# A change to a kernel

A Trainium2 kernel in raw Bass. Each change is traced through the code before it is run; then its result is given, and at the end why.

## The inputs

From the reference program:

~~~python
D_MODEL = 2048
BATCH = 1
SEQ = 256
DEPTH = 2
CHUNK = 64
QBLOCK = 128
N_MIXERS = 2
N_SB_LAYERS = (DEPTH + 1) // 2
N_ML_LAYERS = DEPTH // 2
EPS = 1e-6
SB_HEADS = 16
SB_HEAD_DIM = D_MODEL // SB_HEADS
SB_WIDTH = SB_HEADS * SB_HEAD_DIM
ML_HEADS = 8
ML_QK_DIM = (D_MODEL // 2) // ML_HEADS
ML_V_DIM = D_MODEL // ML_HEADS
ML_QK_WIDTH = ML_HEADS * ML_QK_DIM
ML_V_WIDTH = ML_HEADS * ML_V_DIM
ML_IN_WIDTH = 2 * ML_QK_WIDTH + 2 * ML_V_WIDTH + 2 * ML_HEADS
N_GROUPS = 4
EXPERTS_PER_GROUP = 8
N_EXPERTS = N_GROUPS * EXPERTS_PER_GROUP
TOP_K = 2
EXPERT_FF = D_MODEL // 8
kernel_name = "hybrid_stickbreaking_mlstm_hmoe"
_drawn_inputs = setup_inputs
def setup_inputs(seed: int = 0) -> dict:
    key = jax.random.key(seed)
    ks = jax.random.split(key, 20)
    f32 = jnp.float32
    nrm = lambda k, shape, scale: jax.random.normal(k, shape, f32) * scale
    x = nrm(ks[0], (BATCH, SEQ, D_MODEL), 1.0)
    norm_mix = 1.0 + nrm(ks[1], (DEPTH, D_MODEL), 0.01)
    norm_ffn = 1.0 + nrm(ks[2], (DEPTH, D_MODEL), 0.01)
    norm_final = 1.0 + nrm(ks[3], (D_MODEL,), 0.01)
    sb_w_in = nrm(ks[4], (N_SB_LAYERS, D_MODEL, 3 * SB_WIDTH), D_MODEL ** -0.5)
    sb_w_out = nrm(ks[5], (N_SB_LAYERS, SB_WIDTH, D_MODEL), SB_WIDTH ** -0.5)
    ml_w_in = nrm(ks[6], (N_ML_LAYERS, D_MODEL, ML_IN_WIDTH), D_MODEL ** -0.5)
    ml_b_i = nrm(ks[7], (N_ML_LAYERS, ML_HEADS), 0.1)
    ml_b_f = jnp.linspace(3.0, 6.0, ML_HEADS, dtype=f32)[None, :] + nrm(ks[8], (N_ML_LAYERS, ML_HEADS), 0.1)
    ml_g_head = 1.0 + nrm(ks[9], (N_ML_LAYERS, ML_V_WIDTH), 0.01)
    ml_w_out = nrm(ks[10], (N_ML_LAYERS, ML_V_WIDTH, D_MODEL), ML_V_WIDTH ** -0.5)
    moe_w_group = nrm(ks[11], (DEPTH, D_MODEL, N_GROUPS), D_MODEL ** -0.5)
    moe_b_group = nrm(ks[12], (DEPTH, N_GROUPS), 0.01)
    moe_w_expert = nrm(ks[13], (DEPTH, D_MODEL, N_EXPERTS), D_MODEL ** -0.5)
    moe_b_expert = nrm(ks[14], (DEPTH, N_EXPERTS), 0.01)
    moe_w1 = nrm(ks[15], (DEPTH, N_EXPERTS, D_MODEL, EXPERT_FF), D_MODEL ** -0.5)
    moe_w3 = nrm(ks[16], (DEPTH, N_EXPERTS, D_MODEL, EXPERT_FF), D_MODEL ** -0.5)
    moe_w2 = nrm(ks[17], (DEPTH, N_EXPERTS, EXPERT_FF, D_MODEL), EXPERT_FF ** -0.5)
    return {"x": x, "norm_mix": norm_mix, "norm_ffn": norm_ffn, "norm_final": norm_final,
            "sb_w_in": sb_w_in, "sb_w_out": sb_w_out,
            "ml_w_in": ml_w_in, "ml_b_i": ml_b_i, "ml_b_f": ml_b_f, "ml_g_head": ml_g_head,
            "ml_w_out": ml_w_out,
            "moe_w_group": moe_w_group, "moe_b_group": moe_b_group,
            "moe_w_expert": moe_w_expert, "moe_b_expert": moe_b_expert,
            "moe_w1": moe_w1, "moe_w3": moe_w3, "moe_w2": moe_w2}
def setup_inputs(seed=0):
    import zlib
    import numpy as np
    out = dict(_drawn_inputs(seed))
    spreads = {}
    factors = {'norm_final': 34.599,
     'ml_b_i': 64.0,
     'ml_g_head': 13.208,
     'moe_b_group': 2.768,
     'moe_b_expert': 2.706}
    for name, (base, spread) in spreads.items():
        noise = np.random.default_rng([zlib.crc32(name.encode()), seed]).standard_normal(out[name].shape)
        drawn = base * np.exp(spread * noise) if base else spread * noise
        out[name] = __import__('jax').numpy.asarray(drawn.astype(out[name].dtype))
    for name, factor in factors.items():
        out[name] = (out[name] * factor).astype(out[name].dtype)
    return out
~~~

## The kernel

This version passes the check below. Parts that the changes do not touch are left out, as marked.

~~~python
from contextlib import ExitStack
import numpy as np
import concourse.bass as bass
from concourse import mybir
F32 = mybir.dt.float32
F32R = mybir.dt.float32r
I32 = mybir.dt.int32
ALU = mybir.AluOpType
ACT = mybir.ActivationFunctionType
AX = mybir.AxisListType.X
P = 128
D = 2048
T = 256
TB = T // P
KT = D // P
EPS = 1e-6
SB_HEADS, SB_DH = 16, 128
# ... lines 18 to 20 left out
FF = D // 8
# ... lines 22 to 25 left out
HILO = 3
SLOT = 2048
# ... lines 28 to 30 left out
CSLOT = 4
TRI = 384
CLAMP = 40.0
SBG = 4
MLG = 2
NGROUP = 4
GATE_M = 5 * ML_HEADS
# ... lines 38 to 41 left out
BANKS = ["T0", "T1", "A0", "A1", "G0", "G1", "S0", "S1"]
ARENA = 5920
# ... lines 44 to 50 left out
MIX_SLOTS = 12 * NGROUP + 16
# ... lines 52 to 55 left out
            (38, "suffix", 2), (42, "suffix", 3), (50, "out", 2), (54, "out", 3)]
FIRST_STEPS = [(1 + n, "squares", n) for n in range(8)] + [(13, "rstd", 0), (27, "row", 0)]
ROUTER_STEPS = [(66, "turn", 0), (74, "turn", 1), (82, "logits", 0), (90, "logits", 1), (104, "turn", 2),
# ... lines 59 to 64 stand in the diff
def schedule(steps, slots, ends, scale=1.0, more=(), split_from=2):
    found = [(8 * (j - 2), 0, "split", j) for j in range(split_from, slots)]
    found += [(int(at * scale), 1 + n / 100, name, k) for n, (at, name, k) in enumerate(steps)]
    found += [(at, 0.5, "chunk", c) for c, at in enumerate(ends)]
    found += [(at, 2, name, k) for at, name, k in more]
    return [(at, name, k) for at, _, name, k in sorted(found)]
TURN_BANKS = (("T0", "T1", "A0", "A1", "S0", "S1", "T0", "T1"), ("T0", "T1", "A0", "A1", "T0", "T1", "S0", "S1"))
GROUP_ENDS = (32, 64, 96)
FIRST_X_ENDS = (40, 64, 96)
# ... lines 74 to 82 stand in the diff
    first = {}
    def phase(name, **n):
        first[name] = dict(total)
        for k, v in n.items():
            for b in BANKS:
                if b == k or b[0] == k:
                    total[b] += v
    phase("scales", S=1)
    for layer in (0, 1):
        phase(("norm_mix", layer), T=2, A=1, S=1)
# ... lines 93 to 99 stand in the diff
        phase(("gather", layer), G=2)
        phase(("moe", layer), G=5 * NQUAD - 2, A=2 * NQUAD, T=2 * NQUAD, S=4 * NQUAD)
    return first
def build(nc, x_in, norm_mix, norm_ffn, norm_final, sb_w_in, sb_w_out, ml_w_in, ml_b_i, ml_b_f,
          ml_g_head, ml_w_out, moe_w_group, moe_b_group, moe_w_expert, moe_b_expert,
          moe_w1, moe_w3, moe_w2, out):
    first_use = bank_uses()
    ctx = ExitStack()
    with ctx:
        place = [(nc.sbuf_base + 63) // 64 * 64]
        def at(name, offset, shape, dt=F32):
            return nc.alloc_sbuf_tensor_at(name, shape, dt, offset=offset)
        def sb(name, shape, dt=F32):
            size = 4 * int(np.prod(shape[1:]))
            offset = place[0]
            place[0] += (size + 63) // 64 * 64
            return at(name, offset, shape, dt)
        def sem(name):
            return ctx.enter_context(nc.semaphore(name))
        KB = 1024
        x = sb("x", [P, TB, D])
        expert_scale = sb("expert_scale", [P, 2, KT])
        scales = sb("scales", [P, 5, KT])
        ident = sb("ident", [P, P])
        before = sb("before", [P, P])
        ones = sb("ones", [P, P])
        fold = sb("fold", [P, CAP])
        iota = sb("iota", [P, CAP])
        thresholds = sb("thresholds", [1, T // CAP - 1])
        router_w = sb("router_w", [P, KT, ROUTER])
        router_b = sb("router_b", [P, ROUTER])
        gate_hi = sb("gate_hi", [P, KT * 2 * ML_HEADS], F32R)
        gate_lo = sb("gate_lo", [P, KT * 2 * ML_HEADS], F32R)
        gate_b = sb("gate_b", [ML_HEADS, 2])
        sumsq_c = sb("sumsq_c", [P, TB, XC])
        sumsq = sb("sumsq", [P, TB])
        mean_eps = sb("mean_eps", [P, TB])
        rstd = sb("rstd", [P, TB])
        neg_rstd = sb("neg_rstd", [P, TB])
        newton = sb("newton", [P, TB])
        extra_f = sb("extra_f", [1, 1])
        extra_i = sb("extra_i", [1, 1], I32)
        count_max = sb("count_max", [1, 1])
        count_lt = sb("count_lt", [1, T // CAP - 1])
        rows_at = place[0]
        h = sb("h", [P, TB, D])
        o_hi = at("o_hi", rows_at, [P, KT, T], F32R)
# ... lines 147 to 152 stand in the diff
        place[0] += (RING - 1) * 8 * KB
        ring = at("ring", ring_at, [P, RING, SLOT])
        last_scale = ring[:, 12, :]
        w_hi = at("w_hi", ring_at + 3 * 8 * KB, [P, HILO, SLOT], F32R)
        w_lo = at("w_lo", ring_at + 6 * 8 * KB, [P, HILO, SLOT], F32R)
        o_lo = at("o_lo", ring_at + 9 * 8 * KB, [P, KT, T], F32R)
        arena_three = at("arena_three", ring_at + 11 * 8 * KB, [P, 4096])
        arena = sb("arena", [P, ARENA])
        turned_slots = at("turned_slots", turned_at, [P, PLACES - RING, SLOT])
# ... lines 162 to 166 left out
        class Region:
            def __init__(self, whole):
                self.whole, self.at = whole, 0
            def __call__(self, *shape):
                n = int(np.prod(shape))
                view = self.whole[:, self.at:self.at + n]
                self.at += n
                assert self.at <= self.whole.shape[1], self.at
# ... lines 175 to 177 left out
        rstd_row = arena[:, ARENA - T:]
# ... lines 179 to 181 left out
        qT, kT = r(SBG, T), r(SBG, T)
# ... lines 183 to 197 left out
        qkT = r(MLG, 2, T)
# ... lines 199 to 201 left out
        r.at = at_rows + 7 * T
# ... lines 203 to 205 left out
        r.at = at_rows
# ... lines 207 to 219 left out
        r.at = SLOT + KT * P + 2 * COLS
# ... lines 221 to 228 left out
        psum = {b: ctx.enter_context(nc.psum_tensor(f"psum_{b}", [P, 512], F32)) for b in BANKS}
        filled = {b: sem(f"filled_{b}") for b in BANKS}
        emptied = {b: sem(f"emptied_{b}") for b in BANKS}
# ... lines 232 to 236 left out
        split_read = sem("split_read")
# ... lines 238 to 270 left out
        gate_log = sem("gate_log")
        gate_rows = sem("gate_rows")
        gate_exp = sem("gate_exp")
# ... lines 274 to 279 stand in the diff
        gated_ready = sem("gated_ready")
        group_shift = sem("group_shift")
        group_exp = sem("group_exp")
# ... lines 283 to 291 left out
        over = [{n: sem(f"over_{n}_{layer}") for n in (
            "slots", "rows_filled", "rows", "spread_filled", "spread", "w_loaded", "w_used", "acc",
            "turned", "exp", "hid", "y", "scattered", "done")} for layer in (0, 1)]
        out_ready = sem("out_ready")
        out_stored = sem("out_stored")
        block = ctx.enter_context(nc.Block())
# ... lines 298 to 308 stand in the diff
        def value_chunk(layer):
# ... lines 310 to 316 stand in the diff
            return bank, chunk_filled(layer, i, c, b), psum[bank][:, :], v_raw[:, b, :]
        def mix_slot(layer, i, j):
            return i * 12 + (layer * MIX_SLOTS + j)
        def slot_place(j):
            return (j + 2) % RAW
        def split_was_read(layer, i, j):
            if j < 0:
                i, j = i - 1, j + 12
            if isinstance(i, int) and i == NGROUP:
                c, n = OUT_ORDER[j]
# ... lines 327 to 336 stand in the diff
            former = layer * -(-(MIX_SLOTS - j % RAW) // RAW)
            act.wait_ge(raw_loaded[j % RAW], i * (16 * 12 // RAW) + 16 * (former + j // RAW + 1))
            if not (isinstance(i, int) and i == 0 and j < HILO):
                act.wait_ge(*split_was_read(layer, i, j - HILO))
            act.copy(w_hi[:, slot_place(j), :], ring[:, slot_place(j), :]).then_inc(hi_made, 1)
        def split_lo(dve, layer, i, j):
            dve.wait_ge(hi_made, mix_slot(layer, i, j) + 1)
            dve.tensor_tensor(w_lo[:, slot_place(j), :], ring[:, slot_place(j), :], w_hi[:, slot_place(j), :].bitcast(F32),
                              ALU.subtract).then_inc(lo_made, 1)
        def half_slot(tensor, j, half):
            return tensor[:, slot_place(j), half * (SLOT // 2):(half + 1) * (SLOT // 2)]
        def half_lo(eng, j, half):
            return eng.tensor_tensor(half_slot(w_lo, j, half), half_slot(ring, j, half),
                                     half_slot(w_hi, j, half).bitcast(F32), ALU.subtract)
        def first_slot_hi(act, half):
            act.wait_ge(raw_loaded[0] if half else first_half_loaded, 16)
            act.copy(half_slot(w_hi, 0, half), half_slot(ring, 0, half)).then_inc(hi_made if half else first_half_hi, 1)
# ... lines 354 to 356 left out
        def overflow_passes(eng, layer, expert, after=None):
# ... lines 358 to 377 left out
        def w13_tile(i, q, k):
            j = 4 * q + 2 * (k // 8)
            one, three = places_of(i)[j], places_of(i)[j + 1]
# ... lines 381 to 387 left out
        def _(sp_eng):
            def mix_stream(layer, i, slots=range(12)):
                w = (ml_w_in if layer else sb_w_in)[0].rearrange("(k p) n -> p k n", p=P)
                for j in slots:
# ... lines 392 to 396 left out
                    if layer and c == 0:
                        part, k8 = j // 2, 8 * (j % 2)
                        dst = ring[:, slot_place(j), :].rearrange("p (k n) -> p k n", k=8)
                        src = w[:, k8:k8 + 8, bass.ds(i * FF + part * ML_HEADS * ML_DQ, FF)]
                    else:
                        dst = ring[:, slot_place(j), :].rearrange("p (k n) -> p k n", k=4)
                        src = w[:, k0:k0 + 4, bass.ds(i * COLS + c * D, COLS)]
                    sp_eng.dma_start(dst, src).then_inc(raw_loaded[j % RAW], 16)
            def out_stream(layer):
                w = (ml_w_out if layer else sb_w_out)[0].rearrange("(k p) n -> p k n", p=P)
                for j, (c, n) in enumerate(OUT_ORDER):
                    sp_eng.wait_ge(lo_made, mix_slot(layer, NGROUP, j) + (1 - RAW))
# ... lines 409 to 412 left out
                    if j in AT_ATTENDED:
                        sp_eng.wait_ge(filled["T1"], first_use["mix", layer]["T1"] + (3 if layer else 2) * NGROUP)
# ... lines 415 to 421 left out
            def moe_load(layer, i, j):
                n = places_of(i)[j]
                dst = place_view(n)
# ... lines 425 to 428 left out
                elif isinstance(i, int) and i == NQUAD - 1 and j >= 5 * QUAD:
                    dc, k0 = 2 + (j - 5 * QUAD) // 2, 2 * (i * QUAD + 2 * (j % 2))
                    dst = dst[:, 0, :].rearrange("p (k n) -> p k n", k=4)
                    src = moe_w2[layer].rearrange("e (k p) n -> p (e k) n", p=P)[:, k0:k0 + 4, dc * COLS:(dc + 1) * COLS]
                else:
# ... lines 434 to 436 left out
                    dst = dst.rearrange("p s (k n) -> p s k n", k=2)
                sp_eng.dma_start(dst, src).then_inc(slot_loaded[n], 16)
            def first_two_quads(layer):
# ... lines 440 to 443 left out
                for m, j in enumerate((8, 9, 16)):
                    sp_eng.wait_ge(lo_made, mix_slot(layer, NGROUP, last + m) + 1)
                    load(0, j)
                for m, j in enumerate((12, 6, 10)):
                    sp_eng.wait_ge(*split_was_read(layer, NGROUP, last + m))
# ... lines 449 to 534 left out
        def _(pool):
# ... lines 536 to 597 left out
            for hd in range(ML_HEADS):
                pool.wait_ge(decay_exp, hd + 1)
                keep_causal(diagonals(decay[:, hd, :]), False).then_inc(decay_masked, 1)
            pool.wait_ge(filled["G1"], first_use["moe", 1]["G1"] + 10)
            pool.dma_start(last_scale[:, :], norm_final.partition_broadcast(P)).then_inc(last_scale_loaded, 16)
        @block.tensor
        def _(pe):
            def claim(b, n):
                if not (isinstance(n, int) and n == 0):
                    pe.wait_ge(emptied[b], n)
            def mm(dst, lhsT, rhs, start, stop):
                return pe.matmul(dst, lhsT, rhs, start=start, stop=stop, skip_group_check=True)
# ... lines 610 to 615 left out
            def turn_x(layer, units):
                for u in units:
                    if layer == 0:
                        pe.wait_ge(x_loaded[u // 2], 16)
                    if layer:
                        for b in range(TB):
                            pe.wait_ge(emptied[f"S{b}"], first_use["moe", 0][f"S{b}"] + 4 * (NQUAD - 1) + u // 2 + 1)
# ... lines 623 to 637 left out
            def router_step(layer, step, c):
                base = first_use["norm_ffn", layer]
                if step == "turn one":
# ... lines 641 to 647 left out
                    last.then_inc(filled[f"A{b}"], 1)
                    return
                if step == "logits one":
                    b = c
                    pe.wait_ge(emptied[f"A{b}"], base[f"A{b}"] + XC)
# ... lines 653 to 665 left out
                else:
# ... lines 667 to 669 left out
                    for n in range(2):
                        pe.wait_ge(emptied[f"A{n}"], base[f"A{n}"] + c + 1)
# ... lines 672 to 675 left out
            def gates_logits():
# ... lines 677 to 679 left out
                dst = psum["T0"][0:GATE_M, 0:T]
# ... lines 681 to 687 left out
            def gates_turn():
# ... lines 689 to 691 left out
                claim("T1", base["T1"])
# ... lines 693 to 698 left out
            def gates_spread(hd):
                bank = ("A0", "A1")[hd % 2]
                if hd == 0:
                    pe.wait_ge(ones_set, 1)
                claim(bank, first_use["gates", 1][bank] + hd // 2)
                mm(psum[bank][:, 0:T], selector[:, hd, :], g_m, True, True).then_inc(filled[bank], 1)
            def three(dst, rows, b, k, w, first, last_one):
                hi, lo = rows
                t = slice(b * P, (b + 1) * P)
                mm(dst, hi[:, k, t], w_hi[:, w[0], w[1]], first, False)
                mm(dst, hi[:, k, t], w_lo[:, w[0], w[1]], False, False)
                return mm(dst, lo[:, k, t], w_hi[:, w[0], w[1]], False, last_one)
            def three_turned(dst, k, w, first, last_one):
                mm(dst, w_hi[:, w[0], w[1]], xT_hi[:, k, :], first, False)
                mm(dst, w_hi[:, w[0], w[1]], xT_lo[:, k, :], False, False)
                return mm(dst, w_lo[:, w[0], w[1]], xT_hi[:, k, :], False, last_one)
            def project(layer, i, event):
                base = first_use["mix", layer]
                for j in range(12):
# ... lines 718 to 725 stand in the diff
                        pe.wait_ge(lo_made, mix_slot(layer, i, j) + 1)
                    if layer and c == 0:
# ... lines 728 to 745 stand in the diff
                            order = [(2 * n + m, kk) for kk0 in (0, 2) for n in range(2) for kk in (kk0, kk0 + 1)
                                     for m in range(2)]
                        for hd, kk in order:
                            k = (j % 4) * 4 + kk
                            if isinstance(i, int) and i == 0 and j == 1 and kk == 0 and hd % 2 == 0:
                                turn_x(layer, (4, 5) if hd == 0 else (6, 7))
                            if hd % 2 == 0:
                                if kk == 0:
                                    begin(hd // 2)
                                if isinstance(i, int) and i == 0 and c == 0 and hd == 0 and kk % 2 == 0:
                                    wait_turned(layer, (k // 2,))
# ... lines 757 to 763 stand in the diff
                            if k == KT - 1 and hd % 2 == 1:
                                last.then_inc(filled[bank], 1)
                    else:
                        for b in range(TB):
                            begin(b)
# ... lines 769 to 785 stand in the diff
                if step == "score":
                    if k == 0:
                        wait_chunk(0, g, 0)
                        wait_chunk(0, g, 1)
                    claim(a, g * 2 + base[a] + k // 2)
                    mm(psum[a][:, 0:T], kT[:, k, 0:P], qT[:, k, :], True, False)
                    mm(psum[a][:, T:TRI], kT[:, k, P:T], qT[:, k, P:T], False, True).then_inc(filled[a], 1)
# ... lines 793 to 798 left out
                if step == "out":
# ... lines 800 to 802 left out
                    claim(t, g * 2 + base[t] + k // 2)
                    v = v_raw[:, :, k * SB_DH:(k + 1) * SB_DH]
                    mm(psum[t][:, 0:T], v[:, 0, :], prob[:, k % 2, 0:T], True, False)
                    mm(psum[t][:, P:T], v[:, 1, :], prob[:, k % 2, T:TRI], False, True).then_inc(filled[t], 1)
            def ml_step(g, step, k):
                base = first_use["mix", 1]
# ... lines 809 to 815 stand in the diff
                    mm(psum[a][:, T:TRI], kk[:, P:T], q[:, P:T], False, True).then_inc(filled[a], 1)
                if step == "num":
                    if k == 0:
                        wait_chunk(1, g, 1)
                    pe.wait_ge(weights_ready, g * MLG + k + 1)
                    claim("T0", g * 3 + base["T0"] + k)
                    claim("T1", g * 3 + base["T1"] + k)
# ... lines 823 to 826 left out
                if step == "join":
                    pe.wait_ge(gated_ready, g * MLG + k + 1)
                    claim(t, g * 3 + base[t] + 2)
# ... lines 830 to 834 left out
            def mix(layer):
                step = ml_step if layer else sb_step
                def first_group(m):
                    for at_, name, k in SCHEDULES[layer, "first"]:
                        if at_ == m:
                            if name == "row":
                                rstd_rows(layer)
                            elif name == "gates":
                                gates_logits()
                            elif name == "columns":
# ... lines 845 to 859 left out
            def project_out(layer, event):
                base = first_use["out", layer]
                for j, (c, n) in enumerate(OUT_ORDER):
                    banks = [f"{'GS'[c % 2]}{b}" for b in range(TB)]
# ... lines 864 to 866 left out
                    if j in (0, 6):
                        for t in ("T0", "T1"):
                            per = 3 if layer else 2
                            pe.wait_ge(emptied[t], first_use["mix", layer][t] + per * (NGROUP if j else NGROUP - 1))
                    pe.wait_ge(lo_made, mix_slot(layer, NGROUP, j) + 1)
# ... lines 872 to 874 left out
                    for m, (kk, b) in enumerate(order):
# ... lines 876 to 879 left out
                        if k == KT - 1:
                            last.then_inc(filled[banks[b]], 1)
                    if n != 3:
                        last.then_inc(split_read, 1)
# ... lines 884 to 925 left out
            def quad(layer, i, more):
# ... lines 927 to 934 left out
                def turn_gated():
                    pe.wait_ge(disp_gated, i + (layer * NQUAD + 1))
                    for b in range(TB):
                        claim(f"G{b}", i * 5 + base[f"G{b}"])
                        pe.transpose(psum[f"G{b}"][:, 0:P], disp_g[:, b, :], ident[:, :]).then_inc(filled[f"G{b}"], 1)
                def up(q, half):
# ... lines 941 to 945 left out
                    if half:
                        last.then_inc(filled[f"A{q % 2}"], 1)
# ... lines 948 to 958 left out
                else:
                    for b in range(2):
                        pe.wait_ge(emptied[f"G{b}"], i * 5 + base[f"G{b}"])
# ... lines 962 to 1017 left out
            def first_rows(layer, half):
# ... lines 1019 to 1024 left out
                for b in range(2):
                    pe.wait_ge(emptied[f"G{b}"], base[f"G{b}"] + half + 1)
# ... lines 1027 to 1033 left out
            def overflow(layer):
# ... lines 1035 to 1071 left out
                overflow_passes(pe, layer, expert, lambda: pe.wait_ge(o["done"], 1))
# ... lines 1073 to 1086 left out
        def _(act):
# ... lines 1088 to 1117 left out
            def take_values(layer, i):
                if isinstance(i, int) and i == 0:
                    act.wait_ge(rstd_ready, 2 * layer + 1)
                bank, full, src, dst = value_parts(layer, i, 0)
                act.wait_ge(*full)
                act.activation(dst, src, ACT.Copy, scale=rstd[:, 0:1]).then_inc(emptied[bank], 1)
# ... lines 1124 to 1126 left out
            def sb_group(kind, g, i):
                base = first_use["mix", 0]
                for _, step, k in SCHEDULES[0, kind]:
# ... lines 1130 to 1146 left out
                    if step == "chunk" and kind == "first" and k == 2:
# ... lines 1148 to 1158 left out
                    if step == "out":
                        act.wait_ge(filled[t], g * 2 + (base[t] + k // 2 + 1))
                        act.copy(o_hi[:, bass.ds(g * SBG + k, 1), :], psum[t][:, 0:T].unsqueeze(1)).then_inc(out_hi_made, 1)
            def ml_group(kind, g, i):
                base = first_use["mix", 1]
                for _, step, k in SCHEDULES[1, kind]:
# ... lines 1165 to 1173 left out
                    if step == "turn one" and k == 0:
                        last_chunk(1)
                    if step == "chunk" and kind != "out" and k == 1:
# ... lines 1177 to 1183 stand in the diff
                    if step == "chunk" and kind == "out" and k < XC - 1:
                        chunk_squares(1, k)
                    if step == "gates":
# ... lines 1187 to 1189 left out
                    if step == "num":
                        act.wait_ge(head_squares, g * MLG + k + 1)
# ... lines 1192 to 1194 left out
                    if step == "join":
                        act.wait_ge(filled[t], g * 3 + (base[t] + 3))
                        for n in range(2):
                            at_ = bass.ds((g * MLG + k) * 2 + n, 1)
                            act.activation(o_hi[:, at_, :], psum[t][:, n * T:(n + 1) * T].unsqueeze(1), ACT.Copy,
                                           scale=scales[:, 4, at_]).then_inc(out_hi_made, 1)
            def chunk_squares(layer, c):
                for b in range(TB):
                    bank = f"{'GS'[c % 2]}{b}"
# ... lines 1204 to 1207 left out
            def last_chunk(layer):
                c = XC - 1
                for b in range(TB):
                    bank = f"{'GS'[c % 2]}{b}"
# ... lines 1212 to 1248 left out
            def gates_decay(hd):
# ... lines 1250 to 1252 left out
                act.wait_ge(filled[a], first_use["gates", 1][a] + hd // 2 + 1)
# ... lines 1254 to 1257 left out
            def experts(layer):
# ... lines 1259 to 1270 left out
                def quad(i, more):
# ... lines 1272 to 1283 left out
                    for dc in range(4):
# ... lines 1285 to 1296 left out
                        else:
                            for c in {1: (0, 1), 2: (2,), 3: (3,)}.get(dc, ()):
                                for b in range(TB):
                                    act.wait_ge(emptied[f"S{b}"], base[f"S{b}"] + 4 * (NQUAD - 1) + c + 1)
# ... lines 1301 to 1305 left out
            def overflow(layer):
                o = over[layer]
                def expert(k, e):
                    act.wait_ge(o["spread_filled"], k + 1)
                    act.copy(spread[0:CAP, :, :].rearrange("p b t -> p (b t)"), psum["G1"][0:CAP, 0:T]).then_inc(o["spread"], 1)
# ... lines 1311 to 1318 left out
            for layer in (0, 1):
                group = ml_group if layer else sb_group
# ... lines 1321 to 1329 left out
        def _(dve):
# ... lines 1331 to 1384 left out
            def take_row(layer):
                dve.wait_ge(filled["T1"], first_use["row", layer]["T1"] + 1)
                dve.tensor_copy(rstd_row, psum["T1"][:, 0:T]).then_inc(emptied["T1"], 1)
                dve.drain()
            def times_row(dst, bank, scale):
                src = psum[bank][:, :].rearrange("p (n t) -> p n t", n=2)
                row = rstd_row.unsqueeze(1).to_broadcast([P, 2, T])
                if scale == 1.0:
                    op = dve.tensor_tensor(dst, src, row, ALU.mult)
                else:
                    op = dve.scalar_tensor_tensor(out=dst, in0=src, scalar=scale, in1=row, op0=ALU.mult, op1=ALU.mult)
                op.then_inc(emptied[bank], 1)
            def take_chunk(layer, i, c):
                if c == value_chunk(layer):
# ... lines 1399 to 1409 stand in the diff
                                  scales[:, 2 + layer, :].unsqueeze(2).to_broadcast([P, KT, ROUTER]), ALU.mult)
                dve.drain().then_inc(router_scaled, 1)
            def common_step(layer, kind, step, k, i):
                if step == "split":
                    split_lo(dve, layer, i, k)
                if step == "chunk":
# ... lines 1416 to 1418 left out
                        add_chunk(layer, k)
                    else:
# ... lines 1421 to 1426 stand in the diff
                if step == "row":
                    take_row(layer)
# ... lines 1429 to 1436 left out
            def refine(r_, v_, t_):
# ... lines 1438 to 1441 left out
                dve.tensor_scalar(t_, t_, -0.5, 1.5, ALU.mult, ALU.add)
# ... lines 1443 to 1445 left out
            def sb_group(kind, g, i):
                base = first_use["mix", 0]
                for _, step, k in SCHEDULES[0, kind]:
                    t, a = f"T{k % 2}", f"A{k % 2}"
                    common_step(0, kind, step, k, i)
                    if step == "chunk":
                        if kind == "first" and k == 2:
# ... lines 1453 to 1465 left out
                    if step == "out":
                        dve.wait_ge(out_hi_made, g * SBG + k + 1)
                        at_ = bass.ds(g * SBG + k, 1)
                        dve.tensor_tensor(o_lo[:, at_, :], psum[t][:, 0:T].unsqueeze(1), o_hi[:, at_, :].bitcast(F32),
                                          ALU.subtract).then_inc(emptied[t], 1)
            def ml_group(kind, g, i):
                base = first_use["mix", 1]
                for _, step, k in SCHEDULES[1, kind]:
                    t, a = f"T{k % 2}", f"A{k % 2}"
# ... lines 1475 to 1480 left out
                        continue
                    hd = g * MLG + k
# ... lines 1483 to 1489 stand in the diff
                        dve.reciprocal(sig, sig)
                        dve.drain()
                    if step == "score":
                        dve.wait_ge(filled[a], g + (base[a] + 1))
                        dve.wait_ge(decay_masked, ML_HEADS)
                        dve.scalar_tensor_tensor(out=weights[:, k, :].unsqueeze(1), in0=psum[a][:, 0:TRI].unsqueeze(1),
                                                 scalar=ML_DQ ** -0.5, in1=decay[:, bass.ds(hd, 1), :],
                                                 op0=ALU.mult, op1=ALU.mult).then_inc(emptied[a], 1)
                        dve.drain().then_inc(weights_ready, 1)
                    if step == "num":
# ... lines 1500 to 1507 left out
                        dve.tensor_tensor(den.unsqueeze(2), den.unsqueeze(2), m_col[:, :, bass.ds(hd, 1)], ALU.max)
# ... lines 1509 to 1516 left out
                        for b in range(TB):
                            dve.tensor_tensor_reduce(gated[:, k, b, :], hs[:, b, :], hs[:, b, :], 1.0, 0.0,
                                                     ALU.mult, ALU.add, ssq[:, b:b + 1])
# ... lines 1520 to 1522 left out
                    if step == "gate":
                        dve.wait_ge(head_seed, g * MLG + k + 1)
# ... lines 1525 to 1530 left out
                    if step == "join":
                        dve.wait_ge(out_hi_made, SB_HEADS + g * (2 * MLG) + (2 * k + 2))
# ... lines 1533 to 1572 left out
            def add_chunk(layer, c):
                for b in range(TB):
# ... lines 1575 to 1577 left out
                    dve.tensor_tensor(xs, xs, psum[bank][:, :], ALU.add).then_inc(emptied[bank], 1)
# ... lines 1579 to 1586 left out
            def route(layer):
# ... lines 1588 to 1634 left out
                dve.tensor_reduce(dm, dm4, AX, ALU.add).then_inc(top2_gap, 1)
# ... lines 1636 to 1671 left out
            def experts(layer):
# ... lines 1673 to 1679 left out
                def quad(i, more):
# ... lines 1681 to 1692 left out
                    def silu(q):
                        t = f"T{q % 2}"
                        dve.wait_ge(silu_exp, i * QUAD + (layer * EXPERTS + q + 1))
                        dve.tensor_scalar(sg, ex, 1.0, None, ALU.add).then_inc(exp_taken, 1)
# ... lines 1697 to 1716 left out
                    for dc in range(4):
                        for b in range(TB):
# ... lines 1719 to 1721 left out
                            dve.tensor_tensor(xs, xs, psum[s][:, :], ALU.add).then_inc(emptied[s], 1)
# ... lines 1723 to 1743 left out
            def overflow(layer):
                o = over[layer]
                dve.sem_inc(o["w_used"], 1)
                def expert(k, e):
                    for b in range(TB):
                        at = posm[:, b, bass.ds(e, 1)]
# ... lines 1750 to 1778 left out
                def after():
                    dve.drain().then_inc(o["done"], 1)
# ... lines 1781 to 1785 left out
            for layer in (0, 1):
                group = ml_group if layer else sb_group
# ... lines 1788 to 1820 left out
~~~

## The check

Each version is built for the chip and then run in the instruction-level simulator with its race detector on. The run must end, and the outputs must be finite and agree with the reference within bounds. A version can fail by a data race, a semaphore race, a deadlock, NaN or inf, wrong values, a read of memory that it has not written, or a refusal by the build. The simulator fills memory that was never written with NaN and refuses most reads of bytes that still belong to an earlier tile.

## Change 1, to the kernel above

~~~diff
--- before.py
+++ after.py
@@ -59,6 +59,7 @@
                 (114, "logits", 2), (126, "turn one", 0), (129, "logits one", 0), (130, "turn one", 1), (131, "logits one", 1)]
 ML_STEPS = [(0, "score", 0), (4, "sigmoid", 0), (8, "score", 1), (12, "num", 0), (20, "gate", 0),
             (27, "num", 1), (29, "sigmoid", 1), (36, "gate", 1), (39, "join", 0), (54, "join", 1)]
+QUERY_STEPS = [(17, "query", 0)]
 GATE_STEPS = (FIRST_STEPS + [(34, "gates", 0), (54, "columns", 0)] + [(66 + 3 * n, "spread", n) for n in range(8)])
 FIRST_X_STEPS = ([(9 + n if n < XC else 17 + n - XC, "squares", n) for n in range(8)]
                  + [(21, "rstd", 0), (38, "row", 0)])
@@ -74,9 +75,9 @@
 OUT_ENDS = (56, 64, 96, 128)
 SCHEDULES = {}
 for _layer, _steps in ((0, SB_STEPS), (1, ML_STEPS)):
-    SCHEDULES[_layer, "first"] = (schedule(GATE_STEPS, 14, GROUP_ENDS) if _layer else
+    SCHEDULES[_layer, "first"] = (schedule(GATE_STEPS + QUERY_STEPS, 14, GROUP_ENDS) if _layer else
                                   schedule(FIRST_X_STEPS, 14, FIRST_X_ENDS, split_from=3))
-    SCHEDULES[_layer, "group"] = schedule(_steps, 14, GROUP_ENDS)
+    SCHEDULES[_layer, "group"] = schedule(_steps + (QUERY_STEPS if _layer else []), 14, GROUP_ENDS)
     SCHEDULES[_layer, "out"] = schedule(_steps, 16, OUT_ENDS, 0.75, ROUTER_STEPS)
 def bank_uses():
     total = {b: 0 for b in BANKS}
@@ -93,7 +94,7 @@
         phase(("row", layer), T1=1)
         if layer:
             phase(("gates", layer), T=1, A=ML_HEADS // 2)
-        phase(("mix", layer), G=2 * NGROUP, S=NGROUP, T=(3 if layer else 2) * NGROUP, A=(1 if layer else 2) * NGROUP)
+        phase(("mix", layer), G=2 * NGROUP, S=(2 if layer else 1) * NGROUP, T=(3 if layer else 2) * NGROUP, A=(1 if layer else 2) * NGROUP)
         phase(("out", layer), G=2, S=2)
         phase(("norm_ffn", layer), A=XC, T0=1)
         phase(("route", layer), G0=1, S0=1)
@@ -147,6 +148,7 @@
         turned_at = place[0]
         xT_hi = sb("xT_hi", [P, KT, T], F32R)
         xT_lo = sb("xT_lo", [P, KT, T], F32R)
+        xT_pair = at("xT_pair", turned_at, [P, 2, KT, T], F32R)
         xT = at("xT", turned_at, [P, KT, T])
         arena_two = at("arena_two", turned_at + 24 * KB, [P, 2048])
         ring_at = place[0]
@@ -274,6 +276,7 @@
         decay_exp = sem("decay_exp")
         decay_masked = sem("decay_masked")
         ones_set = sem("ones_set")
+        query_key_ready = sem("query_key_ready")
         weights_ready = sem("weights_ready")
         head_squares = sem("head_squares")
         head_seed = sem("head_seed")
@@ -298,11 +301,16 @@
         def turned_bank(layer, u):
             order = TURN_BANKS[layer]
             return order[u], first_use["norm_mix", layer][order[u]] + order[:u].count(order[u])
-        def group_bank(c, b):
-            return f"{'GSG'[c]}{b}"
+        def group_bank(layer, c, b):
+            return f"{('GSG', 'SGS')[layer][c]}{b}"
+        def chunk_use(layer, i, c, b):
+            if layer:
+                return i * 2 + (first_use["mix", 1][group_bank(1, c, b)] + (c > 0))
+            return i * (1 if c == 1 else 2) + (first_use["mix", 0][group_bank(0, c, b)] + c // 2)
         def chunk_filled(layer, i, c, b):
-            bank = group_bank(c, b)
-            return filled[bank], i * (1 if c == 1 else 2) + (first_use["mix", layer][bank] + c // 2 + 1)
+            return filled[group_bank(layer, c, b)], chunk_use(layer, i, c, b) + 1
+        def query_use(i, hd):
+            return i * 2 + first_use["mix", 1][f"G{hd}"]
         def out_filled(layer, c, b):
             bank = f"{'GS'[c % 2]}{b}"
             return filled[bank], first_use["out", layer][bank] + c // 2 + 1
@@ -310,7 +318,7 @@
             return 1 if layer else 2
         def value_parts(layer, i, b):
             c = value_chunk(layer)
-            bank = group_bank(c, b)
+            bank = group_bank(layer, c, b)
             if layer:
                 return (bank, chunk_filled(layer, i, c, b), psum[bank][:, :].rearrange("p (h n) -> p h n", h=MLG),
                         v_one[:, b, :, 0:ML_DV])
@@ -327,10 +335,14 @@
                 if n == 3:
                     return out_filled(layer, c, 1)
                 done = sum(1 for _, m in OUT_ORDER[:j + 1] if m < 3)
-                return split_read, layer * (9 * NGROUP + 12) + 9 * NGROUP + done
+                return split_read, layer * (9 * NGROUP + 12) + (8 if layer else 9) * NGROUP + done
             c = j // 4
             if j % 4 == 3:
                 return chunk_filled(layer, i, c, 1)
+            if layer and j == 1:
+                return filled["G1"], query_use(i, 1) + 1
+            if layer:
+                return split_read, i * 8 + (9 * NGROUP + 12 + 3 * c + j % 4 + 1 - (j > 1))
             return split_read, i * 9 + (layer * (9 * NGROUP + 12) + 3 * c + j % 4 + 1)
         def split_hi(act, layer, i, j):
             n = mix_slot(layer, i, j)
@@ -718,8 +730,7 @@
                     c = j // CSLOT
                     def begin(n):
                         if j % CSLOT == 0:
-                            bank = group_bank(c, n)
-                            claim(bank, i * (1 if c == 1 else 2) + (base[bank] + c // 2))
+                            claim(group_bank(layer, c, n), chunk_use(layer, i, c, n))
                     if layer == 0 and isinstance(i, int) and i == 0 and j == 0:
                         pe.wait_ge(first_half_lo, 1)
                     else:
@@ -728,18 +739,21 @@
                         for hd in range(MLG):
                             if isinstance(i, int) and i == 0 and j == 0 and hd == 1:
                                 turn_x(layer, (6, 7))
-                            begin(hd)
+                            bank = f"{'GS'[j // 2]}{hd}"
+                            if j % 2 == 0:
+                                claim(bank, chunk_use(1, i, 0, hd) if j else query_use(i, hd))
                             for kk in range(8):
                                 k = (j % 2) * 8 + kk
                                 if isinstance(i, int) and i == 0 and j < 2 and hd == 0 and kk % 2 == 0:
                                     wait_turned(layer, (k // 2,))
                                 if kk % 2 == 0:
                                     event(8 * j + 4 * hd + kk // 2)
-                                last = three_turned(psum[f"G{hd}"][:, (j // 2) * T:(j // 2 + 1) * T], k,
-                                                    (slot_place(j), slice(kk * FF + hd * P, kk * FF + (hd + 1) * P)),
-                                                    k == 0, k == KT - 1)
-                                if k == KT - 1 and j == 3:
-                                    last.then_inc(filled[f"G{hd}"], 1)
+                                part = slice(kk * FF + hd * P, kk * FF + (hd + 1) * P)
+                                mm(psum[bank][:, :].rearrange("p (n t) -> p n t", n=2), w_hi[:, slot_place(j), part],
+                                   xT_pair[:, :, k, :], k == 0, False)
+                                last = mm(psum[bank][:, 0:T], w_lo[:, slot_place(j), part], xT_hi[:, k, :], False, k == KT - 1)
+                                if k == KT - 1:
+                                    last.then_inc(filled[bank], 1)
                     elif layer == 0 and c < 2:
                         order = [(2 * n + m, kk) for n in range(2) for kk in range(4) for m in range(2)]
                         if isinstance(i, int) and i == 0 and j == 0:
@@ -757,7 +771,7 @@
                                     if j == 0 and kk == 2:
                                         pe.wait_ge(lo_made, 1)
                                 event(8 * j + 4 * (hd // 2) + kk)
-                            bank = group_bank(c, hd // 2)
+                            bank = group_bank(0, c, hd // 2)
                             last = three_turned(psum[bank][:, (hd % 2) * T:(hd % 2 + 1) * T], k,
                                                 (slot_place(j), slice(kk * COLS + hd * P, kk * COLS + (hd + 1) * P)),
                                                 k == 0 and hd % 2 == 0, k == KT - 1)
@@ -769,17 +783,15 @@
                             for kk in range(4):
                                 k = (j % 4) * 4 + kk
                                 event(8 * j + 4 * b + kk)
-                                last = three(psum[group_bank(c, b)][:, :], (xT_hi, xT_lo), b, k,
+                                last = three(psum[group_bank(layer, c, b)][:, :], (xT_hi, xT_lo), b, k,
                                              (slot_place(j), slice(kk * COLS, (kk + 1) * COLS)), k == 0, k == KT - 1)
                                 if k == KT - 1:
-                                    last.then_inc(filled[group_bank(c, b)], 1)
-                    if j % CSLOT != 3:
+                                    last.then_inc(filled[group_bank(layer, c, b)], 1)
+                    if j % CSLOT != 3 and not (layer and j == 1):
                         last.then_inc(split_read, 1)
             def wait_chunk(layer, i, c):
-                base = first_use["mix", layer]
                 for b in range(TB):
-                    bank = group_bank(c, b)
-                    pe.wait_ge(emptied[bank], i * (1 if c == 1 else 2) + (base[bank] + c // 2 + 1))
+                    pe.wait_ge(emptied[group_bank(layer, c, b)], chunk_use(layer, i, c, b) + 1)
             def sb_step(g, step, k):
                 base = first_use["mix", 0]
                 t, a = f"T{k % 2}", f"A{k % 2}"
@@ -809,7 +821,7 @@
                 t, a = f"T{k}", f"A{k}"
                 if step == "score":
                     if k == 0:
-                        wait_chunk(1, g, 0)
+                        pe.wait_ge(query_key_ready, g * MLG + MLG)
                     claim(a, g + base[a])
                     q, kk = qkT[:, k, 0, :], qkT[:, k, 1, :]
                     mm(psum[a][:, 0:T], kk[:, 0:P], q, True, False)
@@ -1177,7 +1189,7 @@
                         take_values(1, i)
                     if step == "chunk" and kind != "out" and k == 2:
                         for b in range(TB):
-                            bank = group_bank(2, b)
+                            bank = group_bank(1, 2, b)
                             act.wait_ge(*chunk_filled(1, i, 2, b))
                             act.activation(o_exp[:, b, :], psum[bank][:, :], ACT.Exp, scale=neg_rstd[:, b:b + 1]
                                            ).then_inc(emptied[bank], 1)
@@ -1399,11 +1411,26 @@
                     bank, full, src, dst = value_parts(layer, i, 1)
                     dve.wait_ge(*full)
                     dve.tensor_scalar(dst, src, rstd[:, 1:2], None, ALU.mult).then_inc(emptied[bank], 1)
-                elif c < 2:
+                elif layer and c == 0:
+                    sum_halves(1, [chunk_filled(1, i, 0, n) for n in range(MLG)], "S")
+                    for n in range(MLG):
+                        dve.tensor_tensor(qkT[:, n, :, :], qkT[:, n, :, :], rstd_row.unsqueeze(1).to_broadcast([P, 2, T]), ALU.mult)
+                    dve.drain().then_inc(query_key_ready, MLG)
+                elif layer == 0 and c < 2:
                     for n in range(TB):
-                        dve.wait_ge(*chunk_filled(layer, i, c, n))
-                        dst = qkT[:, n, :, :] if layer else (qT, kT)[c][:, 2 * n:2 * n + 2, :]
-                        times_row(dst, group_bank(c, n), SB_DH ** -0.5 if layer == 0 and c == 0 else 1.0)
+                        dve.wait_ge(*chunk_filled(0, i, c, n))
+                        times_row((qT, kT)[c][:, 2 * n:2 * n + 2, :], group_bank(0, c, n), SB_DH ** -0.5 if c == 0 else 1.0)
+            def sum_halves(m, ready, banks):
+                for n in range(MLG):
+                    dve.wait_ge(*ready[n])
+                    dve.tensor_copy(qkT[:, n, m, :], psum[f"{banks}{n}"][:, T:2 * T])
+                dve.drain()
+                for n in range(MLG):
+                    bank = f"{banks}{n}"
+                    dve.tensor_tensor(qkT[:, n, m, :], qkT[:, n, m, :], psum[bank][:, 0:T], ALU.add).then_inc(emptied[bank], 1)
+                dve.drain()
+            def take_query(i):
+                sum_halves(0, [(filled[f"G{n}"], query_use(i, n) + 1) for n in range(MLG)], "G")
             def scale_router(layer):
                 dve.wait_ge(small_loaded[layer], 16 * (LAYER_LOADS if layer else SMALL_LOADS))
                 dve.tensor_tensor(router_w[:, :, :], router_w[:, :, :],
@@ -1421,6 +1448,8 @@
                         take_chunk(layer, i, k)
                     if kind == "first" and k == 2:
                         scale_router(layer)
+                if step == "query":
+                    take_query(i)
                 if step == "rstd":
                     make_rstd(2 * layer)
                     make_diag()
@@ -1483,7 +1512,7 @@
                     if step == "sigmoid":
                         if k == 0:
                             for b in range(TB):
-                                dve.wait_ge(emptied[f"G{b}"], g * 2 + (base[f"G{b}"] + 2))
+                                dve.wait_ge(emptied[f"S{b}"], g * 2 + (base[f"S{b}"] + 2))
                         sig = o_exp[:, :, k * ML_DV:(k + 1) * ML_DV]
                         dve.tensor_scalar(sig, sig, 1.0, None, ALU.add)
                         dve.drain()
~~~

### Trace

1. Hunks in order.
- `QUERY_STEPS` adds `(17, "query", 0)`. It joins the layer 1 "first" and "group" schedules, not "out".
- `bank_uses` gives S `2 * NGROUP` uses in layer 1.
- `xT_pair` is a new name at `turned_at`, [P, 2, 16, 256] F32R.
- `query_key_ready` is a new semaphore.
- `group_bank`, `chunk_use`, `chunk_filled` and `query_use` put layer 1's key in S, values in G, output gate in S, and the query in G.
- `split_was_read` counts 8 per layer 1 group, and slot 1 is observed through `filled["G1"]`.
- `project` does two matmuls per k instead of three and closes each bank at k = 15.
- The score wait moves to `query_key_ready`. The Exp read and the sigmoid wait move to S.
- DVE gains `sum_halves` and `take_query`, and `times_row` now serves layer 0 only.

2. Does `xT_pair` cover the right bytes? `xT_hi` takes 16*256*4 = 16384 bytes, a multiple of 64, so `xT_lo` starts at `turned_at` + 16384. Index 1 of `xT_pair` has a step of 4096 elements, also 16384 bytes. So `xT_pair[:, :, k, :]` is hi k then lo k. Only `xT_hi` and `xT_lo` write these bytes, so the read comes under another name with the same F32R type. `wait_turned(layer, (k // 2,))` stands before the hd = 0 reads for both slots, and hd = 1 follows in order. The old matmuls read both halves after the same waits. Whether some builder check goes by name is not shown.

3. Are the matmul operands legal? The destination viewed as [P, 2, 256] is 512 fp32, exactly one bank. The moving side is 512 columns with a step of 4096, which fits 16 bits. The stationary side is `w_hi[:, slot_place(j), part]`, 128 columns.

4. Do the accumulate bits work? At k = 0 the first matmul has start True over all 512 columns: it clears the bank's bits, then overwrites and sets them. The `w_lo` matmul on 0:T then adds. k = 1..15 add on both halves. Columns 0:T hold hi·xhi + lo·xhi and T:2T hold hi·xlo; their sum is the former three products. The Trainium skill's PSUM page says the last flag has no observable effect, so T:2T lacking a stop changes no data, and `skip_group_check=True` is passed.

5. Bank use numbers, with g and s the first uses of G and S in mix 1. Group 0: query claims G at g, key claims S at s, value claims G at g+1, output gate claims S at s+1. Group 1: g+2, s+2, g+3, s+3. Group 3 ends at g+8 and s+8, equal to the totals 2*NGROUP. The claim expression at j = 0 is `query_use(i, hd)` and at j = 2 `chunk_use(1, i, 0, hd)`; j = 4 and 8 use `begin`. Each use is emptied once per bank: query and key in `sum_halves`, values by ACT for b = 0 and DVE for b = 1, Exp by ACT for both. The sigmoid wait `g * 2 + (base[S] + 2)` is the output gate's emptying. `wait_chunk(1, g, 1)` gives 2g + base + 2 on G, the value's emptying.

6. Layer 0 must keep its numbers: c = 0 gives i*2+0 on G, c = 1 i*1+0 on S, c = 2 i*2+1 on G. These match the removed expressions.

7. Split counts. Layer 1 increments occur for j = 0, 2, 4, 5, 6, 8, 9, 10. The formula gives 1, 2, 3, 4, 5, 6, 7, 8. For j = 1 the wait is `filled["G1"]` at 2i+g+1; the hd = 1 matmul of k = 15 is the last reader of slot 1, and matmuls complete in program order. j = 3, 7, 11 use S1 at 2i+s+1, G1 at 2i+g+2 and S1 at 2i+s+2. The output part starts at 48 + 32 + done, and the layer 0 part is 36 + 12 = 48. At i = NGROUP, j = 0..2 look back at 9, 10, 11 of group 3: 24 + 48 + 7 = 79, 80, then S1. All agree.

8. Could DVE overwrite `qkT` while scores still read it? In a group, DVE passes score 0 at 0 and score 1 at 8, waiting for `filled[a]` in each, then reaches query at 17. The increment sits on the last matmul of each score. So the group g reads of m = 0 are finished before the group i writes. Key is later, at 32.

9. Could the new DVE wait lock up? The query wait needs slot 1's matmuls, events 8..15. Slots 2 and 3 are split before 17. Split 4 at 16 has its hi copy wait for `filled["G1"]` of the query, which needs no later split. PE's num 0 at event 12 needs weights from score 0, already issued on DVE. PE first needs the query emptied at j = 4, event 32. Key filling needs slot 3, split at 8; its emptying at 32 precedes j = 8. In the first group, `rstd_rows` at 27 and `take_row` at 27 lie before the key scaling at 32, and the query step at 17 does not read `rstd_row`. No cycle appears.

10. Does moving the first query write from 32 to 17 hit other arena data? Gate work starts at 34, and `qkT` was live then already. What lives between 17 and 32 includes the diagonal from `make_diag` at 13, read by PE at 27. Its place is left out, so an overlap can be neither shown nor excluded. Earlier MoE matmuls precede `filled["G1"]` on PE.

11. DVE data path. `tensor_copy` reads PSUM T:2T, then a drain, then `tensor_tensor` with one PSUM input, then a drain. The in-place multiply by the broadcast row has both inputs in SBUF starting at partition 0, and `rstd_row` was drained after its copy. The final `dve.drain().then_inc(query_key_ready, MLG)` follows. PE waits for g*2 + 2; the increments reach 2, 4, 6, 8. Only DVE increments, so one increment meets each wait. Both q and k end scaled once.

12. An increment of 2 on a compute instruction: the Trainium skill's overview states that compute semaphores increment by 1. No printed passing line uses more on a compute engine. The printed code does not show whether the builder refuses it; this remains a risk, not a finding.

13. PSUM sharing: while DVE reads G, PE writes S for the key, and the value claims G only after emptying. While DVE reads S, PE is in G. While ACT reads S for the output gate, PE is in G for the next query or output chunk 0, and the next S claim waits for emptying. Gate steps use T and A. No same-bank pair is unordered.

14. "query" on ACT and PE: the visible branches test names explicitly, and names such as "split" already pass through them. The remaining branches are left out.

15. Weighing: bank counts, split counts, the sum of halves and the ordering all agree. The riskiest new access is the DVE write of `qkT[:, n, 0, :]` at 17, closed against score reads by `dve.wait_ge(filled[a], g + (base[a] + 1))`. The residual risks are the hidden place of the diagonal, the alias name and the increment of 2. The forecast is that the check passes.

Verdict before the run: it passes the check (chance of passing: 75 in 100).

### Result

The version read memory that it had not written, or went out of bounds.

~~~text
RuntimeError: Attempt to read data for sbuf tensor xT_pair_77 (id: 34) accessed memory that's potentially conflicting with
  - xT_hi_75 (line 112, 
~~~

## Trying a fix

The message refuses a read through `xT_pair_77` (id: 34), because its bytes conflict with `xT_hi_75`, to which "line 112" belongs; it is cut there. The change adds `xT_pair = at("xT_pair", turned_at, ...)` as a third allocation over `xT_hi` and `xT_lo`. `project` waits in `wait_turned`, then the first layer 1 query matmul reads `xT_pair[:, :, k, :]`. The order and addresses agree, 16*256*4 = 16384 bytes per half, but the bytes were written under other names, and nothing writes through `xT_pair`. Step 2 left open whether names matter. A repair must give writers and the paired read one tensor. Making both halves views of a single allocation does this once; a copy would need another 32768 bytes. Other printed overlays keep their own writers.

~~~diff
--- before.py
+++ after.py
@@ -147,7 +147,7 @@
         o_hi = at("o_hi", rows_at, [P, KT, T], F32R)
         turned_at = place[0]
-        xT_hi = sb("xT_hi", [P, KT, T], F32R)
-        xT_lo = sb("xT_lo", [P, KT, T], F32R)
-        xT_pair = at("xT_pair", turned_at, [P, 2, KT, T], F32R)
+        xT_pair = sb("xT_pair", [P, 2, KT, T], F32R)
+        xT_hi = xT_pair[:, 0, :, :]
+        xT_lo = xT_pair[:, 1, :, :]
         xT = at("xT", turned_at, [P, KT, T])
         arena_two = at("arena_two", turned_at + 24 * KB, [P, 2048])
~~~

Writes to either half now belong to `xT_pair`, so the paired read finds its own tensor's bytes. The allocation takes 32768 bytes, as the two did, so later offsets stay. Slicing a view again already works for `qT` and `last_scale`. Risks are a left-out use that needs a whole tensor, and faults the first one hid: the earlier `qkT` write at 17 beside the diagonal, or the new counts. The counts agree, so passing is more likely than not. Chance of passing: 74 in 100.

The patched version passed the check.

The pass confirms that one allocation with two views satisfies the check; the patched version was not run on a chip. The patch only quiets the check: the program reads and writes the same bytes at the same addresses in the same order, and no part of the change is given up. The lines that write `xT_hi` and `xT_lo` are left out, so that they write through the new views is inferred from the pass. "Other printed overlays keep their own writers" is a guess in part, since the writers of `xT` and `turned_slots` are left out. "A repair must give writers and the paired read one tensor" is too strong: reading `xT_hi` and `xT_lo` with separate matmuls again would also remove the refused read, but it would take back the pairing.

## Why change 1 failed

The deciding rule comes from the stated check and the message: the simulator refuses most reads through one tensor of bytes that still belong to another, this matmul read among them. Before the change, the matmuls read `xT_hi[:, k, :]` and `xT_lo[:, k, :]`, the tensors that were written.

The Trainium skill's SBUF page describes an operand as one start address with steps and counts, so both reads address the same bytes.

On a chip. Only the checker objects to this; by the code and the pages no harm to the result on a chip follows (not run).

The trace in hindsight. Step 2 went wrong. It found the fact that decides the case, "the read comes under another name with the same F32R type", and then left it at "Whether some builder check goes by name is not shown". It took equal addresses and ordered waits to be enough. Its sentence "Only `xT_hi` and `xT_lo` write these bytes" was also unsupported: `xT`, `turned_slots` and, further in, `arena_two` are declared over the same bytes, and their writers are left out.

The check's own text says that the simulator "refuses most reads of bytes that still belong to an earlier tile". Set against that, `at("xT_pair", turned_at, ...)` beside two `sb(...)` tensors, with no write through the new name in the diff, showed the refusal before the run. The check belongs to the simulator, not the builder. Step 15 listed the alias as a residual risk but called the `qkT` write the riskiest new access.

Step 12's worry about `then_inc(query_key_ready, MLG)`, an increment of 2, stands unchanged in the patched version, which was built and passed in the simulator. That pass settles nothing about the chip for this increment.

To carry over. When a change reads live SBUF bytes through a second allocation, check that those bytes were last written under the name that is read. Equal addresses and correct semaphores do not satisfy this simulator for most reads; views of one allocation do, where the bytes read were last written through that allocation.
